# A change to a kernel

A Trainium2 kernel in raw Bass. Each change is traced through the code before it is run; then its result is given, and at the end why.

## The inputs

From the reference program:

~~~python
D_MODEL = 1024
BATCH = 1
SEQ = 256
DEPTH = 2
D_FF = 2816
FFN_HALF = 0.5
DN_HEAD_DIM = 128
DN_HEADS = D_MODEL // 128
DN_WIDTH = DN_HEADS * DN_HEAD_DIM
DN_CONV = 4
DN_CHUNK = 64
SB_HEAD_DIM = 128
SB_HEADS = D_MODEL // 128
SB_WIDTH = SB_HEADS * SB_HEAD_DIM
SB_BLOCK = 128
IN_SIZES = (3 * DN_WIDTH, DN_WIDTH, DN_HEADS, DN_HEADS, SB_WIDTH, SB_WIDTH, SB_WIDTH, D_MODEL, D_MODEL)
N_IN = 4 * DN_WIDTH + 2 * DN_HEADS + 3 * SB_WIDTH + 2 * D_MODEL
RMS_EPS = 1e-6
L2_EPS = 1e-6
HEAD_DIM = 64
MLA_HEADS = 6
MLA_NOPE = 64
MLA_ROPE = 32
MLA_V = 64
MLA_Q_RANK = 256
MLA_KV_RANK = 128
ROPE_THETA = 10000.0
MLA_Q_BLOCK = 128
MOBA_HEADS = 6
MOBA_BLOCK = 256
MOBA_TOPK = 3
MOBA_Q_CHUNK = 32
DIL_PATTERNS = ((128, 1), (512, 4), (2048, 16))
DIL_GROUP_HEADS = 4
DIL_HEADS = DIL_GROUP_HEADS * len(DIL_PATTERNS)
N_ALIBI = DIL_HEADS + MOBA_HEADS
N_BRANCHES = 3
NORM_EPS = 1e-6
NEG_INF = -1e30
MLA_IN = MLA_Q_RANK + MLA_KV_RANK + MLA_ROPE
MLA_OUT = MLA_HEADS * MLA_V
def setup_inputs(seed=0):
    out = dict(first_inputs(seed))
    for name, value in second_inputs(seed + 1).items():
        if name != "x":
            out[name + "_2"] = value
    return out
def setup_inputs(seed=0):
    import zlib
    import numpy as np
    out = dict(_drawn_inputs(seed))
    spreads = {}
    factors = {'ffn1_norm_2': 8.0,
     'mix_norm_2': 8.0,
     'q_norm_2': 8.0,
     'kv_norm_2': 8.0,
     'ffn2_norm_2': 8.0,
     'final_norm_2': 5.171}
    for name, (base, spread) in spreads.items():
        noise = np.random.default_rng([zlib.crc32(name.encode()), seed]).standard_normal(out[name].shape)
        drawn = base * np.exp(spread * noise) if base else spread * noise
        out[name] = jnp.asarray(drawn.astype(out[name].dtype))
    for name, factor in factors.items():
        out[name] = (out[name] * factor).astype(out[name].dtype)
    return out
~~~

## The kernel

This version passes the check below. Parts that the changes do not touch are left out, as marked.

~~~python
from contextlib import ExitStack
import numpy as np
import concourse.bass as bass
from concourse import mybir
F32 = mybir.dt.float32
F32R = mybir.dt.float32r
ACT = mybir.ActivationFunctionType
ALU = mybir.AluOpType
AX = mybir.AxisListType
ds = bass.ds
P = 128
D = 1024
KC = D // P
T = 256
# ... lines 15 to 18 left out
ITEM = 2048
RING = 3
FFN_ITEMS = 3 * UNITS
EPS = 1e-6
NEG = -1e30
HEADS = 8
def const_table():
    j = np.arange(P)[:, None]
    i = np.arange(P)[None, :]
    parts = {
        "ident": (i == j),
        "ones": np.ones((P, P)),
        "triu": (j <= i),
        "decay_mask": np.where(j <= i, 0.0, NEG),
# ... lines 33 to 39 stand in the diff
    ang = np.zeros((P, T), np.float32)
    ang[64:80] = ang[80:96] = inv[:, None] * pos[None, :]
    parts["cos"] = np.cos(ang)
    parts["sin"] = np.sin(ang)
    turn = np.zeros((P, 96))
    for m in range(64, 80):
        turn[m + 16, m] = -1.0
        turn[m, m + 16] = 1.0
    parts["turn"] = turn
    q = np.arange(P)[:, None]
    tiles = [(0, 0), (1, 0), (1, 1)]
    dist = np.concatenate([(P * a + q) - (P * b + i) for a, b in tiles], axis=1).astype(np.float64)
    parts["causal"] = np.where(dist >= 0, 0.0, NEG)
    parts["all"] = np.where(dist >= 0, -dist, NEG)
# ... lines 54 to 56 left out
    at, where = 0, {}
# ... lines 58 to 92 left out
        self.base, self.loads, self.items, self.before = base, list(loads), items, before
# ... lines 94 to 121 left out
def build(nc, a, consts_dram, out_dram):
    where = const_table()[1]
    ncol = max(b for _, b in where.values())
    with ExitStack() as ctx:
        top = [(nc.sbuf_base + 63) // 64 * 64]
        def put(name, shape, dt=F32, at=None):
            here = top[0] if at is None else at
            t = nc.alloc_sbuf_tensor_at(name, [P] + shape, dt, offset=here)
            size = 4 * int(np.prod(shape))
            if at is None:
                top[0] = (here + size + 63) // 64 * 64
            assert here + size <= nc.sbuf_usable_end, (name, here + size, nc.sbuf_usable_end)
            return t
# ... lines 135 to 163 left out
        C = {k: consts[:, lo:hi] for k, (lo, hi) in where.items()}
        ident, ones = C["ident"], C["ones"]
        bank = [ctx.enter_context(nc.psum_tensor(f"bank{b}", [P, 512], F32)) for b in range(8)]
        pair = [b[:, :].rearrange("p (c t) -> p c t", c=2) for b in bank]
        def sem(name):
            return ctx.enter_context(nc.semaphore(name))
        s_const = sem("identity_loaded")
        s_xhalf = [sem(f"x_half{n}_loaded") for n in range(2)]
        s_first = sem("first_rows_loaded")
        s_first_hi = sem("first_rows_hi")
        s_first_lo = sem("first_rows_lo")
        s_gains = sem("gains_loaded")
        s_rest = sem("rest_loaded")
        s_setup = sem("setup_done")
        s_gain = sem("gain_loaded")
        s_xg = sem("x_times_gain")
# ... lines 180 to 185 stand in the diff
        s_used = sem("item_used")
        s_down = sem("way_down")
        s_x = sem("x_updated")
        s_sq = sem("squares")
        s_base = sem("mean_square_part")
        s_root = sem("root_ready")
        s_rstd = sem("rstd_ready")
        s_xhi = sem("normed_hi")
        s_xlo = sem("normed_lo")
        s_gact = sem("gate_activated")
        s_gu = sem("gate_up_first_tokens")
        s_hid = [sem(f"hidden_ready{t}") for t in range(NT)]
        s_hT = sem("hidden_transposed")
# ... lines 199 to 207 left out
        n_gains, n_rest = 4 + 2, 3
# ... lines 209 to 214 left out
        def tok(c):
            return slice(P * c, P * c + P)
        def bc(ap, n):
            return ap.unsqueeze(2).to_broadcast([P, ap.shape[1], n])
        def over(ap, n):
            return ap.unsqueeze(1).to_broadcast([P, n, ap.shape[1]])
        def rows(w):
            return w.rearrange("(k p) n -> p k n", p=P)
        def cols(w, at, n=256):
# ... lines 224 to 226 left out
        def bring(sp, slot, dst, src, free=None):
            sp.lower_val(src.offset * 4)
            if free is not None:
                sp.wait_ge(s_lo, free)
            sp.dma_start(dst, src).then_inc(loaded[slot], 16)
# ... lines 232 to 241 left out
        def product(pe, out, a_hi, a_lo, b_hi, b_lo, start, stop, check=False):
            pe.matmul(out, a_hi, b_hi, start=start, stop=False, skip_group_check=check)
            pe.matmul(out, a_hi, b_lo, start=False, stop=False, skip_group_check=check)
            return pe.matmul(out, a_lo, b_hi, start=False, stop=stop, skip_group_check=check)
        def first_tokens(pe, p, q):
            for t in range(NT):
                for j in range(2):
# ... lines 249 to 252 left out
                    for kc in range(KC):
# ... lines 254 to 257 left out
                        mm = product(pe, pair[j][:, t, 0:n], xn_hi[:, kc, tok(t)], xn_lo[:, kc, tok(t)],
# ... lines 259 to 288 left out
        def half(n):
            return slice(512 * n, 512 * n + 512)
        def turned_x(order, c):
            t, n = order[c]
            s = slice(4 * n, 4 * n + 4)
# ... lines 294 to 301 left out
        def update_dve(dve, q, c, order, done, scale):
# ... lines 303 to 307 left out
            dve.scalar_tensor_tensor(out=x[:, t, half(n)], in0=bank[2 * t + n][:, :], scalar=scale,
                                     in1=x[:, t, half(n)], op0=ALU.mult, op1=ALU.add).then_inc(s_x, 1)
            dve.drain()
# ... lines 311 to 314 left out
        def gain_dve(dve, q, c, order):
# ... lines 316 to 318 left out
            dve.tensor_tensor(xg[:, c, :], x[:, t, half(n)], gain[:, half(n)], ALU.mult).then_inc(s_xg, 1)
        def low_dve(dve, q, c, order):
            src, hi, lo = turned_x(order, c)
            dve.wait_ge(s_xhi, 4 * q + (c + 1))
            dve.tensor_tensor(lo, src, hi.bitcast(F32), ALU.subtract).then_inc(s_xlo, 1)
        def high_act(act, q, c, order):
            src, hi, _ = turned_x(order, c)
            act.wait_ge(s_xT, 4 * q + (c + 1))
            act.activation(hi, src, ACT.Copy).then_inc(s_xhi, 1)
        def square_act(act, q, t, updates):
            act.wait_ge(s_x, 4 * q + updates)
            act.activation(squared[:, t, :], x[:, t, :], ACT.Square, accum_out=squares[:, t:t + 1])
            act.drain()
# ... lines 332 to 334 left out
        def turn_pe(pe, q, c, order):
            pe.wait_ge(s_xg, 4 * q + (c + 1))
            t, n = order[c]
            for k in range(4):
                mm = pe.transpose(b4[2 * t + n][:, k, :], xg[:, c, P * k:P * k + P], ident)
# ... lines 340 to 356 left out
        def first_ffn_act(act, p):
# ... lines 358 to 369 left out
            root_act(act, slice(0, NT))
# ... lines 371 to 392 left out
        def to_ffn_act(act, q, p):
# ... lines 394 to 408 left out
            root_act(act, slice(0, NT))
# ... lines 410 to 431 left out
            if q == 1:
                turn_vecs_pe(pe)
            turn_pe(pe, q, 0, BY_ROWS)
            turn_pe(pe, q, 1, BY_ROWS)
        def turn_vecs_pe(pe):
            pe.wait_ge(s_gains, 16 * n_gains)
            for b in range(4):
                n = ROWS1 if b < 2 else ROWS2
                mm = pe.transpose(bank[7][:, P * b:P * b + n], vrows[0:n, b, :], ident[0:n, 0:n])
            mm.then_inc(s_vT, 1)
        def vecs_dve(dve):
            dve.wait_ge(s_vT, 1)
            for b in range(4):
# ... lines 445 to 450 stand in the diff
            act.activation(squared[:, t, half(n)], x[:, t, half(n)], ACT.Square,
                           accum_out=squares[:, c:c + 1]).then_inc(s_sq, 1)
            act.drain()
        def token_root_act(act, q, t):
            act.wait_ge(s_base, NT * (q // 3) + (t + 1))
            act.activation(root[:, t:t + 1], squares[:, 2 * t + 1:2 * t + 2], ACT.Sqrt, bias=mean_square[:, t:t + 1],
                           scale=1.0 / D).then_inc(s_root, 1)
        def to_mixer_act(act, q, p):
            split_hi(act, p, 0)
            split_hi(act, p, 1)
            act.activation(warm[:, :], eps_col[:, 0:1], ACT.Sqrt)
            chunk_square_act(act, q, 0)
            chunk_square_act(act, q, 1)
# ... lines 464 to 472 left out
        def mean_square_dve(dve, q, t):
            dve.wait_ge(s_sq, mixers(q) + (2 * t + 1))
            dve.tensor_scalar(mean_square[:, t:t + 1], squares[:, 2 * t:2 * t + 1], 1.0 / D, EPS, ALU.mult,
                              ALU.add).then_inc(s_base, 1)
        def scaled_gain_dve(dve, q, t):
# ... lines 478 to 481 left out
            dve.drain()
            for n in range(2):
                dve.scalar_tensor_tensor(out=xg[:, 2 * t + n, :], in0=x[:, t, half(n)], scalar=rstd[:, t:t + 1],
                                         in1=gain[:, half(n)], op0=ALU.mult, op1=ALU.mult).then_inc(s_xg, 1)
# ... lines 486 to 503 left out
        def ffn_sp(sp, p, f, gain_row, gate_w, gate_at, up_w, up_at, down_w):
            bring_gain(sp, p, gain_row)
            def gate_up(slot, u, h, j):
                dst = raw[slot][:, :].rearrange("p (k s n) -> p k s n", k=4, s=2)
                k = slice(4 * h, 4 * h + 4)
# ... lines 509 to 512 left out
            if f == 0:
                dst = raw[0][:, :].rearrange("p (k s n) -> p k s n", k=4, s=2)
                for k, signal in ((slice(0, 2), s_first), (slice(2, 4), loaded[0])):
# ... lines 516 to 528 left out
        def ffn_pe(pe, p, q, f):
# ... lines 530 to 555 left out
            def turn_hidden(u, par):
                for t in range(NT):
                    pe.wait_ge(s_hid[t], f * UNITS + (u + 1))
                for kk in range(2):
                    for t in range(NT):
                        mm = pe.transpose(bank[6 + par][:, 256 * kk + P * t:256 * kk + P * t + P],
                                          hidden[:, t, P * kk:P * kk + P], ident)
# ... lines 563 to 598 left out
        def ffn_act(act, p, q, f):
# ... lines 600 to 608 left out
            def hi_hidden(u, par):
                act.wait_ge(s_hT, f * UNITS + (u + 1))
                act.activation(hid_hi[par][:, :, :], pair[6 + par], ACT.Copy).then_inc(s_hhi, 1)
# ... lines 612 to 636 left out
        def ffn_dve(dve, p, q, f):
# ... lines 638 to 641 left out
            def hide(u, t):
                dve.wait_ge(s_gact, (f * UNITS + u) * 2 + (t + 1))
                dve.scalar_tensor_tensor(out=hidden[:, t, :], in0=bank[gate_bank(u) + t][:, 256:512], scalar=rstd[:, t:t + 1],
                                         in1=gate_act[:, t, :], op0=ALU.mult, op1=ALU.mult).then_inc(s_hid[t], 1)
            def lo_hidden(u, par):
                dve.wait_ge(s_hhi, f * UNITS + (u + 1))
                dve.tensor_tensor(hid_lo[par][:, :, :], pair[6 + par], hid_hi[par][:, :, :].bitcast(F32),
# ... lines 649 to 707 left out
        sq_ = put("sb_qT", [HEADS, T], at=shared + 24576)
        sk_ = put("sb_kT", [HEADS, T], at=shared + 32768)
# ... lines 710 to 733 left out
        w1 = qT[:, :, 0:P]
        o_sq = [put(f"o_sq{c}", [HEADS, P], at=shared + 16384 + 4096 * c) for c in range(NT)]
        oa_hi = put("oa_hi", [KC, T], F32R, at=shared + 24576)
        oa_lo = put("oa_lo", [KC, T], F32R, at=shared + 32768)
        sticks = [put("stick0", [2, 384], at=gain_at), put("stick1", [2, 384], at=shared + 86016)]
        small_at = shared + 89088
        small = {}
        for name, n in (("u", 16), ("absu", 16), ("softp", 16), ("graw", 8), ("gcum", 8), ("key", 8),
                        ("lnss", 8), ("ninv", 8), ("negc", 8), ("kend", 8), ("ssk", 8), ("ssq", 8), ("sso", 8),
                        ("rso", 8), ("alog_e", 8), ("egc", 8)):
            small[name] = put("sm_" + name, [2, n], at=small_at)
            small_at += 8 * n
        sb_ss = put("sb_sums", [4], at=small_at)
# ... lines 747 to 753 stand in the diff
        s_read = sem("proj_read_act")
        s_readv = sem("proj_read_dve")
        s_tap = sem("conv_first_tap")
        s_conv = sem("conv_done")
        s_silu = sem("conv_silu")
        s_kqt = sem("kq_turned")
        s_ksq = sem("kq_squares")
        s_kss = sem("kq_sums")
        s_sm_d = sem("gates_dve")
        s_sm_a = sem("gates_act")
        s_sm_p = sem("gates_pe")
        s_bat = sem("ba_turned")
        s_gt = sem("log_rows")
# ... lines 767 to 799 left out
        s_sp = sem("stick_softplus")
# ... lines 801 to 833 left out
        def bring_phase(sp, p, parts, before=None):
            for j, (kind, arg) in enumerate(p.items):
# ... lines 836 to 838 left out
                for dst, src in parts(kind, arg, raw[j % RING]):
                    bring(sp, j % RING, dst, src, free)
# ... lines 841 to 865 left out
        def store_l(sp, l, G):
            sp.wait_ge(s_la, l * 4 + (2 * G + 2))
            g = slice(4 * G, 4 * G + 4)
            sp.dma_start(l_dram.rearrange("p (c h) n -> p c h n", c=NT)[:, :, g, :], Mi[:, :, g, :]).then_inc(s_ld, 16)
        def load_blocks(sp, l):
            sp.wait_ge(s_ld, 32 * l + 32)
            sp.wait_ge(s_qd, l * 2 + 2)
            for b in range(4):
                s = slice(32 * b, 32 * b + 32)
                sp.dma_start(Ed[16 * b:16 * b + 16, :, :],
                             l_dram[s, :, s].rearrange("j s i -> s j i")).then_inc(s_blk, 16)
        def store_inverses(sp, l):
            sp.wait_ge(s_zero, 32)
            sp.wait_ge(s_solve, l * 2 + 1)
            for b in range(3):
                s, x_ = slice(32 * b, 32 * b + 32), slice(16 * b, 16 * b + 16)
# ... lines 882 to 884 left out
            for b in range(4):
                s, x_ = slice(32 * b, 32 * b + 32), slice(16 * b, 16 * b + 16)
# ... lines 887 to 892 left out
        def mixer1_pe(pe, pm, po, q, l):
            pe.wait_ge(s_rest, 16 * n_rest)
            first_tokens(pe, pm, q)
            for j in range(2, N1):
                kind, slot = KINDS1[j], j % RING
                if kind == "a":
                    by_tiles(pe, pm, j, pair[4], oa_hi, oa_lo, s_oalo, l * 4)
# ... lines 900 to 904 left out
                if kind == "ba":
                    mm = features(pe, slot, pair[j % 2][0:16, :, :], xn_hi, xn_lo, n=16, m=16)
                elif kind in ("sbq", "sbk", "sbv", "z"):
                    mm = tokens(pe, slot, pair[j % 2], xn_hi, xn_lo)
                elif kind == "b":
                    mm = features(pe, slot, pair[j % 2], ob_hi, ob_lo)
                else:
                    mm = features(pe, slot, pair[j % 2], xn_hi, xn_lo)
# ... lines 913 to 941 left out
        def turn_kq_pe(pe, l, n):
            src = (kT, qT)[n // 4]
# ... lines 944 to 947 left out
            for c in range(NT):
                for h in range(2):
                    mm = pe.transpose(b4[KQ_BANK[n % 2]][:, 2 * c + h, :], src[:, 2 * i + h, tok(c)], ident)
            mm.then_inc(s_kqt, 1)
        def turn_ba_pe(pe, l):
            wait_read(pe, l, BA0)
            for c in range(NT):
                mm = pe.transpose(bank[6][:, 64 + 16 * c:80 + 16 * c], ba_rows[0:16, tok(c)], ident[0:16, 0:16])
            mm.then_inc(s_bat, 1)
        def delta_gates_pe(pe, l):
            pe.wait_ge(s_sm_d, l * 3 + 2)
            g = small["graw"][:, :, :]
            pe.matmul(bank[6][:, 0:16], C["triu"], g, start=True, stop=True)
# ... lines 961 to 983 left out
        def turn_v_pe(pe, l, i):
# ... lines 985 to 989 left out
            for h in range(2):
                for c in range(NT):
                    mm = pe.transpose(b4[6][:, 2 * h + c, :], vT[:, 2 * i + h, tok(c)], ident)
            mm.then_inc(s_vt, 1)
        def turn_sb_pe(pe, l, n):
# ... lines 995 to 997 left out
            else:
                pe.wait_ge(s_la, l * 4 + 2)
            for h in range(2):
                for t in range(NT):
                    mm = pe.transpose(b4[5][:, 2 * h + t, :], sb_tok[n % 2][:, t, P * h:P * h + P], ident)
            mm.then_inc(s_sbt, 1)
        def stick_bank(r, i):
            return bank[(6, 3)[r % 2] + i]
        def stick_scores_pe(pe, l, r):
            pe.wait_ge(s_sbr, l * 8 + (2 * r + 2))
            if r < 2:
                pe.wait_ge((s_r, s_la)[r], l * 4 + 4)
            else:
# ... lines 1011 to 1017 stand in the diff
            for i in range(2):
                b, w = stick_bank(r, i), sticks[r % 2][:, i, :]
# ... lines 1020 to 1029 stand in the diff
            for i in range(2):
                h, b, w = 2 * r + i, stick_bank(r, i), sticks[r % 2][:, i, :]
                pe.wait_ge(s_w, l * 8 + (h + 1))
                v = sv[:, :, P * h:P * h + P]
                pe.matmul(b[:, 0:256], v[:, 0, :], w[:, 0:256], start=True, stop=False, skip_group_check=True)
                pe.matmul(b[:, 128:256], v[:, 1, :], w[:, 256:384], start=False, stop=True,
                          skip_group_check=True).then_inc(s_pv, 1)
        def small_blocks(b, m):
            return bank[b][:, :].rearrange("p (c h n) -> p c h n", c=512 // (HEADS * m), h=HEADS)
        def delta_pe(pe, l, step):
            a0, d0 = l * 5, l * 4
            every = [(c, h) for c in range(NT) for h in range(HEADS)]
            def eight(banks, lhs, rhs, start=True, stop=True):
                for h in range(HEADS):
# ... lines 1044 to 1064 left out
            if step == 2:
# ... lines 1066 to 1071 left out
                for h in range(HEADS):
                    mm = pe.transpose(b4[(2, 5)[h // 4]][:, h % 4, :], kT[:, h, tok(0)], ident)
# ... lines 1074 to 1103 left out
            if step == 11:
                for g in range(2):
                    pe.wait_ge(s_on, l * 2 + (g + 1))
                    for h in range(4 * g, 4 * g + 4):
                        for c in range(NT):
                            mm = pe.transpose(b4[(6, 7, 2, 3)[h // 2]][:, 2 * (h % 2) + c, :],
                                              (zs_first if h < 4 else zs)[:, c, P * h:P * h + P], ident)
                    mm.then_inc(s_oat, 1)
        def out1_pe(pe, po, l):
            for i in range(1, 4):
                pe.wait_ge(s_lo, po.base + (i + START))
                features(pe, (i - 1) % RING, pair[4 + i], oa_hi, oa_lo).then_inc(s_used, 1)
            wait_read(pe, l, GA0 + 3)
            return out_pe(pe, po, 3, s_mlo, l * 4, (2, 2, 1, 1, 1, 1))
        def mixer1_act(act, pm, po, q, l):
            act.wait_ge(s_rest, 16 * n_rest)
# ... lines 1120 to 1128 left out
            for j, (kind, arg) in enumerate(pm.items):
# ... lines 1130 to 1149 left out
                b = pair[j % 2]
# ... lines 1151 to 1188 left out
                if j == GB0 + 3:
                    act.drain()
# ... lines 1191 to 1200 left out
        def delta_gates_act(act, l):
# ... lines 1202 to 1204 left out
            act.drain()
            act.activation(small["softp"][:, :, :], small["absu"][:, :, :], ACT.Exp, scale=-1.0)
            act.drain()
# ... lines 1208 to 1225 left out
        def stick_logs_act(act, l, r):
            both = sticks[r % 2]
# ... lines 1228 to 1232 left out
            act.drain()
            act.activation(both[:, :, :], both[:, :, :], ACT.Exp, scale=-1.0)
            act.drain()
            act.activation(both[:, :, :], both[:, :, :], ACT.Ln, bias=eps_col[:, 2:3]).then_inc(s_ln, 1)
        def stick_weights_act(act, l, r):
            for i in range(2):
                act.wait_ge(s_R, l * 8 + (2 * r + i + 1))
                act.activation(sticks[r % 2][:, i, :], stick_bank(r, i)[:, 0:384], ACT.Exp).then_inc(s_w, 1)
# ... lines 1241 to 1288 left out
        def mixer1_dve(dve, pm, po, q, l):
            dve.wait_ge(s_rest, 16 * n_rest)
            for j, (kind, arg) in enumerate(pm.items):
# ... lines 1292 to 1320 left out
                if kind == "b":
# ... lines 1322 to 1325 left out
                    dve.tensor_tensor(gate_b[:, 2 * i:2 * i + 2, :], pair[j % 2], gate_b[:, 2 * i:2 * i + 2, :],
                                      ALU.mult).then_inc(s_readv, 1)
# ... lines 1328 to 1339 left out
        def conv_dve(dve, l, j):
            i = [x for x in range(N1) if KINDS1[x] in "kqv"].index(j)
            src, acc = pair[j % 2], conv_acc[i % 2]
            dve.wait_ge(s_tap, l * 12 + (i + 1))
            for back in range(1, 4):
                for c in range(2):
                    ins = dve.scalar_tensor_tensor(
                        out=acc[:, c, back:T], in0=src[:, c, 0:T - back], scalar=conv_weight(l, i, back, c),
                        in1=acc[:, c, back:T], op0=ALU.mult, op1=ALU.add)
                if back < 3:
                    dve.drain()
            ins.then_inc(s_conv, 1)
        def kq_sums_dve(dve, l, n):
            dst = small[("ssk", "ssq")[n // 4]][:, :, 2 * (n % 4):2 * (n % 4) + 2]
            dve.wait_ge(s_ksq, l * 8 + (n + 1))
            dve.tensor_reduce(dst, kq_sq[:, :, :].rearrange("p (c h) n -> p c h n", c=NT), AX.X,
                              ALU.add).then_inc(s_kss, 1)
        def delta_gates_dve(dve, l, j):
            ba = bank[6][:, 64:96].rearrange("p (c h) -> p c h", c=2)
            if j == 6:
                dve.wait_ge(s_bat, l + 1)
                dve.tensor_scalar(small["u"][:, :, 0:HEADS], ba[:, :, 0:HEADS], -1.0, None, ALU.mult)
                dve.tensor_tensor(small["u"][:, :, HEADS:2 * HEADS], ba[:, :, HEADS:2 * HEADS],
                                  dta[:, 0, l:l + 1, :].to_broadcast([P, 2, HEADS]), ALU.add).then_inc(s_sm_d, 1)
            if j == 8:
                dve.wait_ge(s_sm_a, l * 2 + 1)
                dve.scalar_tensor_tensor(out=small["softp"][:, :, :], in0=small["u"][:, :, :], scalar=0.0,
                                         in1=small["absu"][:, :, :], op0=ALU.max, op1=ALU.add)
                dve.drain()
                dve.scalar_tensor_tensor(out=small["graw"][:, :, :], in0=small["softp"][:, :, HEADS:2 * HEADS],
                                         scalar=-1.0, in1=small["alog_e"][:, 0:1, :].to_broadcast([P, 2, HEADS]),
                                         op0=ALU.mult, op1=ALU.mult).then_inc(s_sm_d, 1)
                dve.tensor_tensor(small["lnss"][:, :, :], small["ninv"][:, :, :], small["softp"][:, :, 0:HEADS],
                                  ALU.add)
            if j == 10:
                dve.wait_ge(s_sm_p, l + 1)
                dve.tensor_copy(small["gcum"][:, :, :], bank[6][:, 0:16].rearrange("p (c h) -> p c h", c=2))
                dve.drain()
                dve.tensor_tensor(small["key"][:, :, :], small["gcum"][:, :, :], small["lnss"][:, :, :], ALU.add)
                dve.drain()
                dve.tensor_tensor(small["kend"][:, :, :], bank[6][:, 16:32].rearrange("p (c h) -> p c h", c=2),
                                  small["key"][:, :, :], ALU.subtract).then_inc(s_sm_d, 1)
            if j == 14:
                dve.wait_ge(s_sm_a, l * 2 + 2)
                dve.tensor_scalar(small["negc"][:, :, :], small["egc"][:, :, :], -1.0, None, ALU.mult)
        def logs_dve(dve, l, p):
            G, c = p // 2, p % 2
            dve.wait_ge(s_gb, l * 4 + (p + 1))
            for h in range(4):
                ins = dve.scalar_tensor_tensor(out=De[p % 2][:, h, :], in0=b4[2][:, h, :],
                                               scalar=small["key"][:, c, 4 * G + h:4 * G + h + 1], in1=C["decay_mask"],
                                               op0=ALU.subtract, op1=ALU.add)
            ins.then_inc(s_dm, 1)
        def l_and_attention_dve(dve, l, p):
# ... lines 1394 to 1396 left out
            for i in range(2):
                o, h, d = key_products(p, i), slice(4 * G + 2 * i, 4 * G + 2 * i + 2), De[p % 2][:, 2 * i:2 * i + 2, :]
                dve.tensor_tensor(Mi[:, c, h, :], o[:, :, 0, :], d, ALU.mult)
                ins = dve.tensor_tensor(At[:, c, h, :], o[:, :, 1, :], d, ALU.mult)
            ins.then_inc(s_la, 1)
        def rhs_dve(dve, l, i):
            dve.wait_ge(s_vt, l * 4 + (i + 1))
            for h in range(2):
                n = 2 * i + h
                ins = dve.tensor_tensor(vT[:, n, :].rearrange("p (c n) -> p c n", c=NT), b4[6][:, 2 * h:2 * h + 2, :],
                                        bc(small["ninv"][:, :, n], P), ALU.mult)
            ins.then_inc(s_r, 1)
        def sb_sums_dve(dve, l, n):
            dve.wait_ge(s_sbsq, l * 8 + (n + 1))
            dve.tensor_reduce(sb_ss[:, :], sb_sq[:, :, :], AX.X, ALU.add).then_inc(s_sbss, 1)
        def sb_scale_dve(dve, l, j, n):
            dve.wait_ge(s_sbroot, l * 8 + (n + 1))
            dve.reciprocal(sb_rn[:, :], sb_root[:, :])
            dve.drain()
            if n >= 2:
                dve.wait_ge(s_sbt, l * 8 + (n - 1))
            dve.tensor_tensor(sb_tok[n % 2][:, :, :].rearrange("p t (h n) -> p (t h) n", h=2), b4[j % 2],
                              bc(sb_rn[:, :], P), ALU.mult).then_inc(s_readv, 1)
        def sb_ready_dve(dve, l, n):
            r, is_k = n // 2, n % 2
            dst = (sq_, sk_)[is_k][:, 2 * r:2 * r + 2, :]
            col = (V_SBQ, V_SBK)[is_k]
            dve.wait_ge(s_sbt, l * 8 + (n + 1))
            dve.tensor_scalar(dst, pair[5], vecs[0][:, l, col:col + 1], float(P) ** 0.5 if is_k else 1.0, ALU.mult,
                              ALU.mult).then_inc(s_sbr, 1)
        def stick_softplus_dve(dve, l, r):
            dve.wait_ge(s_ln, l * 4 + (r + 1))
# ... lines 1429 to 1439 stand in the diff
                dve.wait_ge(s_obhi, l * 8 + (h + 1))
                dve.tensor_tensor(ob_lo[:, h, :], stick_bank(r, i)[:, 0:256], ob_hi[:, h, :].bitcast(F32),
                                  ALU.subtract).then_inc(s_oblo, 1)
        def delta_dve(dve, l, step):
            def wait_pe(n):
                dve.wait_ge(s_dnp, l * 10 + n)
            if step == 1:
                wait_pe(L5B)
                out = small_blocks(5, 32)
                dve.tensor_scalar(Ti[32:64, :, :, 0:32], out[32:64], -1.0, None, ALU.mult)
                dve.tensor_scalar(Ui[0:32, :, :, 32:64], out[0:32], -1.0, None, ALU.mult)
                dve.tensor_scalar(Ui[64:96, :, :, 96:128], out[64:96], -1.0, None, ALU.mult).then_inc(s_dnd, 1)
            if step == 2:
                wait_pe(K0T)
                for i in range(2):
                    ins = dve.tensor_tensor(kT[:, 4 * i:4 * i + 4, tok(0)], b4[(2, 5)[i]],
                                            bc(small["kend"][:, 0, 4 * i:4 * i + 4], P), ALU.mult)
                ins.then_inc(s_dnd, 1)
            if step == 3:
                wait_pe(L6B)
                for c in range(NT):
                    ins = dve.tensor_scalar(Ui[0:64, c, :, 64:128], small_blocks(3 + c, 64)[0:64, 0], -1.0, None,
                                            ALU.mult)
                ins.then_inc(s_dnd, 1)
            if step == 6:
                wait_pe(KS)
                for h in range(HEADS):
                    r1 = vT[:, h, tok(1)]
                    ins = dve.scalar_tensor_tensor(out=r1, in0=b4[(3, 4)[h // 4]][:, h % 4, :],
                                                   scalar=small["negc"][:, 1, h:h + 1], in1=r1,
                                                   op0=ALU.mult, op1=ALU.add)
                ins.then_inc(s_dnd, 1)
            if step == 8:
                dve.wait_ge(s_osq, l * 4 + 4)
                dve.tensor_scalar(small["rso"][:, :, :], small["ssq"][:, :, :], P * EPS, P * EPS * EPS, ALU.mult, ALU.add)
                for c in range(NT):
                    dve.tensor_reduce(small["sso"][:, c, :], o_sq[c][:, :, :], AX.X, ALU.add)
                dve.drain()
                dve.scalar_tensor_tensor(out=small["rso"][:, :, :], in0=small["sso"][:, :, :], scalar=1.0 / P,
                                         in1=small["rso"][:, :, :], op0=ALU.mult, op1=ALU.add).then_inc(s_oss, 1)
            if step == 9:
                dve.wait_ge(s_oroot, l + 1)
                dve.reciprocal(small["rso"][:, :, :], small["sso"][:, :, :])
                dve.drain()
                wait_read(dve, l, Z[3])
                for g in range(2):
                    for h in range(4 * g, 4 * g + 4):
                        for c in range(NT):
                            o = b4[((2, 5), (3, 4))[c][h // 4]][:, h % 4, :]
                            z = (zs_first if h < 4 else zs)[:, c, P * h:P * h + P]
                            ins = dve.scalar_tensor_tensor(out=z, in0=o, scalar=small["rso"][:, c, h:h + 1], in1=z,
                                                           op0=ALU.mult, op1=ALU.mult)
                    ins.then_inc(s_on, 1)
            if step == 11:
                out_gain = vecs[0][:, l, V_DN_OUT:V_DN_OUT + 1]
                for i in range(4):
                    dve.wait_ge(s_oat, l * 2 + (i // 2 + 1))
                    src, s = pair[(6, 7, 2, 3)[i]], slice(2 * i, 2 * i + 2)
                    dve.tensor_scalar(oa_hi[:, s, :], src, out_gain, None, ALU.mult)
                    dve.drain()
                    dve.scalar_tensor_tensor(out=oa_lo[:, s, :], in0=src, scalar=out_gain,
                                             in1=oa_hi[:, s, :].bitcast(F32), op0=ALU.mult,
                                             op1=ALU.subtract).then_inc(s_oalo, 1)
        def out1_dve(dve, pm, po, l):
            split_lo(dve, po, 2)
            for i in range(4):
                s = slice(2 * i, 2 * i + 2)
# ... lines 1507 to 1511 left out
                dve.tensor_tensor(gate_a[:, s, :], pair[4 + i], gate_a[:, s, :], ALU.mult)
                dve.drain()
                dve.tensor_tensor(gate_b[:, s, :], gate_a[:, s, :], gate_b[:, s, :], ALU.add).then_inc(s_mg, 1)
# ... lines 1515 to 1523 left out
        def mixer1_pool(pool, l):
            for p in range(4):
# ... lines 1526 to 1529 left out
                pool.tensor_tensor(gt[p % 2][:, :, :], over(C["triu"], 4),
                                   bc(small["graw"][:, c, 4 * G:4 * G + 4], P), ALU.mult).then_inc(s_gt, 1)
            for G in range(2):
# ... lines 1533 to 1535 left out
                pool.tensor_tensor(qd, qd, egb[:, :, :], ALU.mult).then_inc(s_qd, 1)
            solve_pool(pool, l)
        def solve_pool(pool, l):
# ... lines 1539 to 1542 left out
            pool.drain()
            pool.memset(flat[:, 0:1024:33], 1.0)
            pool.drain()
            for j in range(31):
# ... lines 1547 to 1549 left out
                pool.tensor_tensor(t, Ed[0:n, j, j + 1:32].unsqueeze(2).to_broadcast([n, m, k]),
                                   Xd[0:n, j, 0:k].unsqueeze(1).to_broadcast([n, m, k]), ALU.mult)
                pool.drain()
                ins = pool.tensor_tensor(below, below, t, ALU.subtract)
                if j < 30:
                    pool.drain()
            ins.then_inc(s_solve, 1)
            pool.drain()
# ... lines 1558 to 1564 left out
        qm = put("mla_q", [6, T], at=shared + 55296)
# ... lines 1566 to 1570 left out
        S = put("scores", [3, 384], at=shared + 79872)
# ... lines 1572 to 1595 left out
        s_turn = sem("turned_pe")
        s_rope = sem("rope_done")
# ... lines 1598 to 1602 left out
        s_F = sem("unit_copied")
# ... lines 1604 to 1613 left out
        MOB0, CKV, DIL0, UQ, UKV, GATE0 = (KINDS2.index(k) for k in ("mob", "ckv", "dil", "uq", "kv", "gate"))
# ... lines 1615 to 1618 left out
        def wait_bank2(pe, l, j):
            former = max(i for i in range(j) if bank2(i) == bank2(j) and i not in (UQ, UKV))
            pe.wait_ge(s2_read, l * READ2 + sum(1 for i in range(former + 1) if i not in (UQ, UKV)))
# ... lines 1622 to 1625 left out
        def unit_plan():
# ... lines 1627 to 1631 left out
            for h in range(6):
                units.append((UKV + 2 + h, [(qm[0:96, h, :], km[0:96, h, :], 64 * h, "causal", 1.0)], o_mla, h // 2))
            for i in range(4):
# ... lines 1635 to 1640 left out
                units.append((UKV + 8 + i, heads, o_dil, i // 2))
# ... lines 1642 to 1662 left out
                return [(v[:, 0:3, :], cols(a["w_br_mla_2"][l], at)), (v[:, 3:6, :], cols(a["w_br_moba_2"][l], at)),
                        (v[:, 6:8, :], cols(a["w_br_dil_2"][l], at))]
            bring_phase(sp, pm, proj)
            bring_phase(sp, po, way_out)
        def scores_pe(pe, l, n):
            if n:
                pe.wait_ge(s_B, l * 16 + n)
            if n in (6, 8):
                pe.wait_ge(s_rope, l * 4 + (2 if n == 6 else 4))
            for b, (q, k, _, _, _) in enumerate(units[n][1]):
                if b == 2 and n > 12:
                    pe.wait_ge(s_F8, l * 4 + (n - 12))
                pe.matmul(bank[3 + b][:, 0:P], q[:, 0:P], k[:, 0:P], start=True, stop=True)
                mm = pe.matmul(bank[3 + b][:, P:384], q[:, P:T], k[:, 0:T], start=True, stop=True)
# ... lines 1677 to 1684 stand in the diff
                tiles = range(8)
            for k in tiles:
                mm = pe.transpose(turned_tile(k), S[:, k // 3, P * (k % 3):P * (k % 3) + P], ident)
            mm.then_inc(s_E, 1)
        def values_pe(pe, l, n):
            _, heads, _, _ = units[n]
            lo = 64 * (n % 2)
            if n >= 2 and n % 2 == 0:
                pe.wait_ge(s_L, l * 8 + n // 2)
            pe.wait_ge(s_F, l * 16 + (n + 1))
            for b, (_, _, v, _, _) in enumerate(heads):
                last = b == len(heads) - 1
                pe.matmul(bank[7][lo:lo + 64, 0:T], v2[:, 0, v:v + 64], PT[:, b, 0:T], start=(b == 0), stop=False,
                          skip_group_check=True)
                mm = pe.matmul(bank[7][lo:lo + 64, P:T], v2[:, 1, v:v + 64], PT[:, b, T:384], start=False, stop=last,
                               skip_group_check=True)
            mm.then_inc(s_G, 1)
        def exp_act(act, l, n):
            k = len(units[n][1])
            act.wait_ge(s_B, l * 16 + (n + 1))
            act.activation(S[:, 0:k, 0:P], S[:, 0:k, 0:P], ACT.Exp, bias=nmax[:, 0:1], accum_out=den[:, 0:1])
            act.activation(S[:, 0:k, P:384], S[:, 0:k, P:384], ACT.Exp, bias=nmax[:, 1:2],
                           accum_out=den[:, 1:2]).then_inc(s_C, 1)
        def copy_act(act, l, n):
            if n < 12:
# ... lines 1710 to 1726 left out
        def max_dve(dve, l, n):
# ... lines 1728 to 1731 left out
            for b, (_, _, _, table, slope) in enumerate(heads):
                dve.scalar_tensor_tensor(out=S[:, b, :], in0=C[table], scalar=float(slope), in1=bank[3 + b][:, 0:384],
                                         op0=ALU.mult, op1=ALU.add)
            dve.drain()
            axis = AX.X if k == 1 else AX.XY
            cut = (lambda s: S[:, 0, s]) if k == 1 else (lambda s: S[:, 0:k, s])
            dve.tensor_reduce(nmax[:, 0:1], cut(slice(0, P)), axis, ALU.max, negate=True)
            dve.tensor_reduce(nmax[:, 1:2], cut(slice(P, 384)), axis, ALU.max, negate=True).then_inc(s_B, 1)
        def probs_dve(dve, l, n):
# ... lines 1741 to 1743 left out
            dve.drain()
            dve.tensor_scalar(S[:, 0:k, 0:P], S[:, 0:k, 0:P], rden[:, 0:1], None, ALU.mult)
            dve.tensor_scalar(S[:, 0:k, P:384], S[:, 0:k, P:384], rden[:, 1:2], None, ALU.mult).then_inc(s_D, 1)
        def mixer2_pe(pe, pm, po, q, l):
            first_tokens(pe, pm, q)
            for j, (kind, _) in enumerate(MIX2):
# ... lines 1750 to 1766 left out
                        for n in unit_at(j - 2):
                            values_pe(pe, l, n)
                for n in unit_at(j - 1):
                    transposes_pe(pe, l, n)
                for n in unit_at(j):
                    scores_pe(pe, l, n)
                if j == CKV + 2:
                    pe.wait_ge(s_lsq, l + 1)
                    pe.matmul(bank[5][:, 0:T], ones, lsq[:, 0, :], start=True, stop=False)
                    pe.matmul(bank[5][:, 0:T], ones, lsq[:, 1, :], start=False, stop=True)
                    pe.matmul(bank[5][:, T:2 * T], ones, lsq[:, 2, :], start=True, stop=True).then_inc(s_lss, 1)
                if j == UKV + 1:
                    turn = C["turn"][0:96, :]
# ... lines 1780 to 1786 stand in the diff
            n = 128 if kind == "mv2" else 256
            hi, lo = slot_view(w_hi[slot], KC, n), slot_view(w_lo[slot], KC, n)
            out = pair[b][:, half, 0:n] if kind in ("mv", "mv2", "dv") else pair[b][:, half, :]
            for kc in range(KC):
                if kind in ("mv", "mv2", "dv"):
                    tk = slice(P * half, P * half + P)
                    mm = product(pe, out, xn_hi[:, kc, tk], xn_lo[:, kc, tk], hi[:, kc, :], lo[:, kc, :],
                                 kc == 0, kc == KC - 1)
                else:
                    at = 64 if kind == "ckv" and half else P * half
                    mm = product(pe, out, hi[:, kc, at:at + P], lo[:, kc, at:at + P], xn_hi[:, kc, :],
                                 xn_lo[:, kc, :], kc == 0, kc == KC - 1)
            return mm
        UP_BANK = (3, 4, 5, 6, 7, 3)
        def up_q_pe(pe, l):
            slot = UQ % RING
            pe.wait_ge(s_llo, l + 1)
            for i in range(3):
                for hh in range(2):
                    for kc in range(2):
                        at = 576 * kc + 96 * (2 * i + hh)
                        mm = product(pe, pair[UP_BANK[i]][:, hh, :], w_hi[slot][:, at:at + P], w_lo[slot][:, at:at + P],
                                     c_hi[:, kc, :], c_lo[:, kc, :], kc == 0, kc == 1)
                mm.then_inc(s_used if i == 2 else s_up, 1)
        def up_kv_pe(pe, l):
            slot = UKV % RING
            for i in range(3):
# ... lines 1814 to 1817 left out
                for hh in range(2):
                    at = P * (2 * i + hh)
                    mm = product(pe, pair[UP_BANK[3 + i]][:, hh, :], w_hi[slot][:, at:at + P], w_lo[slot][:, at:at + P],
                                 c_hi[:, 2, :], c_lo[:, 2, :], True, True)
                mm.then_inc(s_up, 1)
            for t in range(NT):
                pe.wait_ge(s_upr, l * 8 + (t + 2))
                w = [x_[slot][:, 0:768].rearrange("p (h n) -> p h n", h=6)[:, :, 64:128] for x_ in (w_hi, w_lo)]
                tk = slice(P * t, P * t + P)
# ... lines 1827 to 1829 left out
        def mixer2_act(act, pm, po, q, l):
            for j, (kind, _) in enumerate(MIX2):
                b = pair[bank2(j)]
                if kind == "uq":
                    for i in range(3):
# ... lines 1835 to 1838 left out
                        act.activation(qm[:, 2 * i:2 * i + 2, :], pair[UP_BANK[i]], ACT.Copy).then_inc(s_upr, 1)
                elif kind == "kv":
                    for i in range(3):
                        act.wait_ge(s_up, l * 6 + (i + 3))
                        act.activation(km[:, 2 * i:2 * i + 2, :], pair[UP_BANK[3 + i]], ACT.Copy).then_inc(s_upr, 1)
# ... lines 1844 to 1893 left out
                    sigmoid_act(act, j - (N2 - 3))
            out2_act(act, po, l)
        def mixer2_dve(dve, pm, po, q, l):
            for j, (kind, _) in enumerate(MIX2):
                for n in unit_at(j - 2):
                    if n % 2:
                        out_lo_dve(dve, l, n)
                if j == UKV + 1:
                    for i in range(2):
                        rope_dve(dve, l, i)
                for n in unit_at(j):
                    max_dve(dve, l, n)
                    probs_dve(dve, l, n)
                if j + 3 < N2:
# ... lines 1908 to 1916 stand in the diff
                    dve.drain()
                    for i in range(3):
                        ins = dve.scalar_tensor_tensor(out=latent[:, i, :], in0=latent[:, i, :],
                                                       scalar=vecs[1][:, l, V_QN + i:V_QN + i + 1], in1=linv[:, i // 2, :],
                                                       op0=ALU.mult, op1=ALU.mult)
                    ins.then_inc(s_lat, 1)
                if j == CKV + 4:
                    dve.wait_ge(s_lhi, l + 1)
# ... lines 1925 to 1935 stand in the diff
            ins = dve.tensor_tensor(t, t, turned[0:96, 0:m, :], ALU.add)
            dve.drain()
            if i == 0:
                ins = dve.tensor_copy(km[64:96, :, :], kr[64:96, :].unsqueeze(1).to_broadcast([32, 6, T]))
            ins.then_inc(s_rope, 1)
        def out2_pe(pe, po, l):
            outs = ((o_mla, 0, 3), (o_mob, 3, 3), (o_dil, 6, 2))
            for j in range(4):
                pe.wait_ge(s_lo, po.base + (j + 1 + START))
                if j >= 2:
                    pe.wait_ge(s2_mg, l * 4 + (j - 1))
                if j == 0:
                    pe.wait_ge(s_L, l * 8 + 8)
                if j == 1:
                    pe.wait_ge(s2_read, l * READ2 + READ2)
                for b, ((hi, lo), k0, k) in enumerate(outs):
                    mm = features(pe, j % RING, pair[BR_BANKS[j][b]], hi, lo, k=k, off=256 * k0)
# ... lines 1953 to 1955 left out
        def sigmoid_act(act, j):
            gate = gates2[:, :, :].rearrange("p (i k) t -> p i (k t)", i=3)[:, :, 2 * T * j:2 * T * j + 2 * T]
            act.drain()
            act.activation(gate, gate, ACT.Sigmoid).then_inc(s2_gate, 1)
        def out2_act(act, po, l):
            sigmoid_act(act, 3)
            for j in range(6):
                split_hi(act, po, j + 3)
                if j < 4:
                    s = slice(2 * j, 2 * j + 2)
                    act.wait_ge(s2_mg, l * 4 + (j + 1))
                    act.activation(xn_hi[:, s, :], merged2[:, s, :], ACT.Copy).then_inc(s2_mhi, 1)
        def out2_dve(dve, po, l):
            for j in range(4):
                s = slice(2 * j, 2 * j + 2)
# ... lines 1971 to 1973 left out
                for i in range(3):
                    dve.tensor_tensor(p[i][:, :, :], pair[BR_BANKS[j][i]],
                                      gates2[:, KC * i + 2 * j:KC * i + 2 * j + 2, :], ALU.mult)
                dve.drain()
                dve.tensor_tensor(p[0][:, :, :], p[0][:, :, :], p[1][:, :, :], ALU.add)
                dve.drain()
                dve.tensor_tensor(merged2[:, s, :], p[0][:, :, :], p[2][:, :, :], ALU.add).then_inc(s2_mg, 1)
# ... lines 1981 to 2011 left out
        def bring_small(sp):
# ... lines 2013 to 2021 left out
            rest = slice(P, where["causal"][0])
            sp.dma_start(consts[:, rest], consts_dram[:, rest]).then_inc(s_rest, 16)
            for i, name in enumerate(("dn_dt_bias", "dn_a_log")):
                sp.dma_start(dta[:, i, :, :], W[name].partition_broadcast(P)).then_inc(s_rest, 16)
# ... lines 2026 to 2089 left out
        def _(dve):
# ... lines 2091 to 2110 left out
            def scaled_dve(t):
                dve.wait_ge(s_root, roots(last_norm) + (t + 1))
                dve.reciprocal(rstd[:, t:t + 1], root[:, t:t + 1]).then_inc(s_rstd, 1)
                dve.drain()
                dve.tensor_scalar(xg[:, 2 * t + 1, :], xg[:, 2 * t + 1, :], rstd[:, t:t + 1], None,
                                  ALU.mult).then_inc(s_y, 1)
# ... lines 2117 to 2129 left out
        def _(pool):
            pool.wait_ge(s_rest, 16 * n_rest)
# ... lines 2132 to 2144 left out
~~~

## The check

Each version is built for the chip and then run in the instruction-level simulator with its race detector on. The run must end, and the outputs must be finite and agree with the reference within bounds. A version can fail by a data race, a semaphore race, a deadlock, NaN or inf, wrong values, a read of memory that it has not written, or a refusal by the build. The simulator fills memory that was never written with NaN and refuses most reads of bytes that still belong to an earlier tile.

## Change 1, to the kernel above

~~~diff
--- before.py
+++ after.py
@@ -33,7 +33,6 @@
         "neg_tri": -1.0 * (j >= i),
         "neg_ones": -np.ones((P, P)),
         "sb_neg": np.where(j < i, 0.0, NEG),
-        "sb_mask": (j < i),
     }
     pos = np.arange(T, dtype=np.float32)
     inv = (10000.0 ** (-np.arange(0, 32, 2, dtype=np.float32) / 32)).astype(np.float32)
@@ -180,6 +179,7 @@
         s_xT = sem("x_transposed")
         s_vT = sem("vecs_transposed")
         s_vecs = sem("vecs_ready")
+        s_masks = sem("masks_ready")
         loaded = [sem(f"slot{s}_loaded") for s in range(RING)]
         s_hi = sem("item_hi")
         s_lo = sem("item_lo")
@@ -445,6 +445,9 @@
                 n = ROWS1 if b < 2 else ROWS2
                 ins = dve.tensor_copy(vecs[b // 2][:, b % 2, 0:n], bank[7][:, P * b:P * b + n])
             ins.then_inc(s_vecs, 1)
+            dve.wait_ge(s_rest, 16 * n_rest)
+            dve.tensor_copy(ident_r[:, :], ident)
+            dve.tensor_copy(neg_r[:, :], C["sb_neg"]).then_inc(s_masks, 1)
         def chunk_square_act(act, q, c):
             t, n = BY_ROWS[c]
             act.wait_ge(s_x, 4 * q + (c + 1))
@@ -747,7 +750,9 @@
         sb_root = put("sb_root", [4], at=small_at + 32)
         sb_rn = put("sb_rnorm", [4], at=small_at + 64)
         ba_rows = put("ba_rows", [T], at=small_at + 128)
-        assert small_at + 128 + 1024 <= nc.sbuf_usable_end - 256
+        ident_r = put("ident_r", [P], F32R, at=small_at + 128 + 1024)
+        neg_r = put("stick_mask_r", [P], F32R, at=small_at + 128 + 1536)
+        assert small_at + 128 + 2048 <= nc.sbuf_usable_end - 256
         l_dram = nc.dram_tensor("l_t_scratch", [P, NT * HEADS, P], F32, kind="Internal").ap()
         t_dram = nc.dram_tensor("inv_scratch", [P, NT * HEADS, 64], F32, kind="Internal").ap()
         u_dram = nc.dram_tensor("inv_t_scratch", [P, NT * HEADS, P], F32, kind="Internal").ap()
@@ -1011,7 +1016,11 @@
                 pe.wait_ge(s_oblo, l * 8 + (2 * r - 2))
             for i in range(2):
                 h, b = 2 * r + i, stick_bank(r, i)
-                pe.matmul(b[:, 0:256], sk_[:, h, 0:P], sq_[:, h, :], start=True, stop=False, skip_group_check=True)
+                if l == 0 and r == 0:
+                    pe.wait_ge(s_masks, 1)
+                pe.matmul(b[:, :].rearrange("p (a n) -> p a n", a=4)[:, 0:3:2, :], ident_r[:, :],
+                          over(neg_r[:, :], 2), start=True, stop=False, skip_group_check=True)
+                pe.matmul(b[:, 0:256], sk_[:, h, 0:P], sq_[:, h, :], start=False, stop=False, skip_group_check=True)
                 pe.matmul(b[:, 256:384], sk_[:, h, P:T], sq_[:, h, P:T], start=False, stop=False,
                           skip_group_check=True).then_inc(s_z, 1)
         def stick_sums_pe(pe, l, r):
@@ -1020,10 +1029,8 @@
                 pe.wait_ge(s_sp, l * 8 + (2 * r + i + 1))
                 for out, m, src in ((slice(0, 256), "neg_tri", w[:, 0:256]),
                                     (slice(128, 256), "neg_ones", w[:, 256:384]),
-                                    (slice(256, 384), "neg_tri", w[:, 256:384]),
-                                    (slice(0, 128), "ident", C["sb_neg"][:, 0:P]),
-                                    (slice(256, 384), "ident", C["sb_neg"][:, 0:P])):
-                    mm = pe.matmul(b[:, out], C[m], src, start=False, stop=(m == "ident"), skip_group_check=True)
+                                    (slice(256, 384), "neg_tri", w[:, 256:384])):
+                    mm = pe.matmul(b[:, out], C[m], src, start=False, stop=True, skip_group_check=True)
                 mm.then_inc(s_R, 1)
         def stick_out_pe(pe, l, r):
             wait_read(pe, l, SBV[r])
@@ -1429,11 +1436,7 @@
             for i in range(2):
                 w = sticks[r % 2][:, i, :]
                 dve.scalar_tensor_tensor(out=w, in0=stick_bank(r, i)[:, 0:384], scalar=0.0, in1=w,
-                                         op0=ALU.max, op1=ALU.add)
-            dve.drain()
-            for i in range(2):
-                w = sticks[r % 2][:, i, :].rearrange("p (a n) -> p a n", a=3)[:, 0:3:2, :]
-                dve.tensor_tensor(w, w, over(C["sb_mask"][:, 0:P], 2), ALU.mult).then_inc(s_sp, 1)
+                                         op0=ALU.max, op1=ALU.add).then_inc(s_sp, 1)
         def stick_out_dve(dve, l, r):
             for i in range(2):
                 h = 2 * r + i
@@ -1677,8 +1680,6 @@
             mm.then_inc(s_A, 1)
         def transposes_pe(pe, l, n):
             pe.wait_ge(s_D, l * 16 + (n + 1))
-            if n == 6:
-                pe.wait_ge(s_rope, l * 4 + 4)
             tiles = range(3 * len(units[n][1]))
             if n >= 12:
                 pe.transpose(turned_tile(8), S[:, 2, 2 * P:3 * P], ident).then_inc(s_E8, 1)
@@ -1780,7 +1781,7 @@
                     pe.wait_ge(s_upr, l * 8 + 8)
                     pe.matmul(bank[3][0:96, 0:T], turn, kr[0:96, :], start=True, stop=True).then_inc(s_turn, 1)
                     for i in range(3):
-                        pe.matmul(bank[4 + i][0:96, :], turn, qm[0:96, 2 * i:2 * i + 2, :], start=True,
+                        pe.matmul(bank[TURN_BANK[1 + i]][0:96, :], turn, qm[0:96, 2 * i:2 * i + 2, :], start=True,
                                   stop=True).then_inc(s_turn, 1)
             return out2_pe(pe, po, l)
         def project2(pe, kind, slot, b, half):
@@ -1908,9 +1909,8 @@
                     split_lo(dve, pm, j + 3)
                 else:
                     split_lo(dve, po, j + 3 - N2)
-                if j == UKV + 2:
-                    for i in range(2, 4):
-                        rope_dve(dve, l, i)
+                if j in (UKV + 1, UKV + 2):
+                    rope_dve(dve, l, j - UKV + 1)
                 if j == CKV + 2:
                     dve.wait_ge(s_lroot, l + 1)
                     dve.reciprocal(linv[:, :, :], lroot[:, :, :])
@@ -1925,11 +1925,12 @@
                     dve.tensor_tensor(c_lo[:, :, :], latent[:, :, :], c_hi[:, :, :].bitcast(F32),
                                       ALU.subtract).then_inc(s_llo, 1)
             return out2_dve(dve, po, l)
+        TURN_BANK = (3, 4, 5, 7)
         def rope_dve(dve, l, i):
             dve.wait_ge(s_turn, l * 4 + (i + 1))
             m = 1 if i == 0 else 2
             t = kr[0:96, :].unsqueeze(1) if i == 0 else qm[0:96, 2 * i - 2:2 * i, :]
-            src = pair[3 + i][0:96, 0:m, :]
+            src = pair[TURN_BANK[i]][0:96, 0:m, :]
             dve.tensor_tensor(turned[0:96, 0:m, :], src, over(C["sin"], m)[0:96], ALU.mult)
             dve.tensor_tensor(t, t, over(C["cos"], m)[0:96], ALU.mult)
             dve.drain()
~~~

### Trace

1. The diff, hunk by hunk.
- Constant table: `sb_mask` is removed, so the table narrows by 128 columns (512 bytes per partition).
- New semaphore `s_masks`.
- `vecs_dve`: a wait on `s_rest`, then copies into `ident_r` and `neg_r`; the second copy increments `s_masks`.
- SBUF: `ident_r` and `neg_r`, `[P]` F32R, 512 bytes each, after `ba_rows`; the assert grows by 1024.
- `stick_scores_pe`: a new masking matmul opens each bank's group, and the q.k matmul becomes `start=False`.
- `stick_sums_pe`: the two `ident` matmuls go, and `stop` becomes True on all three left.
- `stick_softplus_dve`: the mask multiply and its drain go; `s_sp` moves to the first op.
- `transposes_pe`: the wait `s_rope >= 4l+4` at n=6 goes.
- Turn matmuls and `rope_dve`: banks 3,4,5,6 become 3,4,5,7. Rope 2 moves to iteration UKV+1; rope 3 stays at UKV+2.

2. Masking matmul shapes. `b` viewed as four blocks of 128, sliced `0:3:2`, gives blocks 0 and 2, columns 0:128 and 256:384. The moving operand is `neg_r` repeated twice, [P,2,128], 256 columns. The stationary operand is `ident_r`, [P,128]. Output [P,2,128] fp32 lies in one 2 KiB bank. Both operands are F32R, the type `product` already feeds from `xn_hi`. A broadcast on a read is only a zero step. The operands are legal.

3. Do the written bits survive the new order? By the Trainium skill's PSUM page, `first_mm` clears the whole bank in the written quadrants and sets bits only on addressed columns of a strided output. After the mask, bits are set on 0:128 and 256:384 and clear on 128:256. The q.k matmul over 0:256 without start adds on 0:128 and overwrites 128:256, setting its bits. The matmul over 256:384 adds to the mask. The later sums then add everywhere. Every column gets exactly its terms, once.

4. Does masking before the softplus change values? out[j,i] = `neg_r[j,i]`, the same as the removed `ident` matmul gave. At a masked place z is about -1e30. The printed chain is exp(-|z|) = 0, then Ln with bias `eps_col[:, 2:3]`. The lines that fill that column and the absolute value are left out; the softplus form needs 1 there, so Ln gives 0. Then max(z,0)+0 = 0, exactly what multiplying by `sb_mask` gave. At unmasked places zero is added. Off-diagonal block 128:256 (keys 0, tokens 1) gets no mask, as before. `stick_weights_act` takes exp(-1e30 + sums) = 0. F32R rounding of -1e30 is harmless, and zero times it is finite.

5. `s_sp` count: two increments per r, one per i, against `8l + 2r+i+1`. r=0: 1,2; r=3: 7,8. Same totals. Increment i now follows the read of bank i and the write of `w_i`, and the sums for i touch only that bank and stick. The removed drain stood between two ops on the same `w`; that second op is gone, so nothing needs it. `stop` carries no effect on silicon.

6. Who writes `ident_r` and `neg_r` before the read? `vecs_dve` copies both, and the increment sits on the second copy of an in-order engine. PE waits `s_masks >= 1` at l=0, r=0; later reads follow in PE order. The source `sb_neg` lies between `ident` and `causal`, inside `rest = slice(P, where["causal"][0])`, and `s_rest >= 48` covers three DMAs. `ident` is loaded under `s_const`; DVE's `s_vT` wait follows PE transposes that read `ident`, so PE must already have waited for it.

7. Can the new `s_rest` wait deadlock? Both `mixer1_dve` and `mixer1_pe` begin with the same wait. The call site of `vecs_dve` is left out; PE turns the vectors at q=1, just before the mixer. The `s_rest` DMAs in `bring_small` show no wait in the printed lines. No cycle is visible.

8. Place of the new tiles. Small tiles: 48 + 104 = 152 entries, times 8 = 1216, so `small_at` ends at shared+90304. `ba_rows` is shared+90432 to 91456; `ident_r` to 91968; `neg_r` to 92480. Would a mixer-2 tile overwrite them before a later mixer 1? `scores` is shared+79872 to 84480. The other mixer-2 tiles are mostly left out, as is `shared` itself. Net growth is 1024 minus the 512 that the table gives back, if the table lies below `shared`. The total cannot be formed.

9. Removed constant: the only printed reader of `sb_mask` is removed too. Others go by name through `C`, so the shift is followed.

10. Turn banks. PE waits `s_upr >= 8l+8` before the turns. Counts: 3 query copies, 3 key copies, and two more. `UP_BANK[4]` is 7, and its reader is the ACT copy into `km`, inside that count. So bank 7 is free of the up projection when the turn writes it. Earlier values outputs in bank 7 must have been cleared before `up_kv_pe` used it; that wait stands in lines left out.

11. Rope indices: at UKV+1, `j-UKV+1` = 2; at UKV+2, 3. Each rope runs once. Rope 2 waits `s_turn >= 4l+3`, met by turns issued at PE iteration UKV+1. `turned` is reused after rope's printed drain following its last read. No deadlock follows: PE's turns wait only on ACT copies.

12. Consumers of the ropes. Unit 6 (head 0) and 7 (head 1) need ropes 0 and 1: `s_rope >= 4l+2` at n=6. Unit 8 needs rope 2 and waits `4l+4`. Heads 4,5 come after. Scores(6) writes bank 3, whose rope-0 read is covered.

13. Removed wait: it kept transposes(6) off the bank rope 3 read, bank 6 before. Rope 3 now reads bank 7, so the transposes no longer need it if `turned_tile` avoids bank 7 (its lines are left out; values output there, so it should). Rope 2 reads bank 5, issued on DVE at UKV+1 ahead of max(6), and transposes(6) waits on `s_D` of unit 6. DVE order covers it.

14. Does anything keep values(6) off bank 7 while rope 3 reads it? Values(6) is issued at UKV+4, ahead of scores(8) and its full `s_rope` wait. It waits `s_L >= 8l+3` and `s_F >= 16l+7`. `s_F` comes from ACT's copy of unit 6. Probs(6) precedes rope 3 on DVE, so `s_D` alone does not cover it. If ACT issues exp(7) before that copy, exp(7)'s wait `s_B >= 16l+8` needs max(7), at DVE UKV+3, after rope 3's drain, and the read is covered. The ACT loop order is in lines left out, as are the waits of the projection at UKV+4. This stays open as a possible race, not a shown one.

15. Weighing. The stick mask rewrite closes on bits, values and counts. What remains is bank 7 between rope 3 and values(6), then tile overlap beyond `ba_rows`. No printed line shows a failure. The riskiest new access is the masking matmul's partial write, closed by the `start=False` q.k matmul over 0:256, which overwrites the clear columns. The forecast is a pass, with a data race on bank 7 as the main alternative.

Verdict before the run: it passes the check (chance of passing: 62 in 100).

### Result

The version failed with a data race.

~~~text
PsumBankConflict: PSUM bank conflict (core 0): PE WRITE(bank7) and the earlier DVE READ(bank7) both use PSUM bank 7, partitions 0-31, and nothing orders them: the earlier instruction is DVE instruction #1116 and engine PE is only synchronized with DVE instructions through #1114.
Prior Instruction I-19387 : DVE TensorTensor wait:S[turned_pe]>=4 out=[dt.float32@turned_156_set:[[512, 96], [1, 512]]] in=[dt.float32@bank7_set:[[512, 96], [1, 512]], dt.float32@consts_50_set+1152:[[3424, 96], [0, 2], [1, 256]]] op=AluOpType.mult 
Current Instruction I-10159 :  PE Matmult wait:S[unit_copied]>=7 out=[dt.float32@bank7_set:[[512, 64], [1, 256]]] in=[dt.float32@probs_t_158_set:[[1152, 128], [1, 256]], dt.float32@values2_145_set:[[3072, 128], [1, 64]]] start_tensor_calc=True stop_tensor_calc=False tile_size=(128, 64) tile_position=(0, 0) 
~~~

## Trying a fix

Step 14 found this fault. `S[unit_copied]>=7` is the `s_F` wait of `values_pe` at l=0, n=6, and DVE #1116 behind `S[turned_pe]>=4` is rope 3. PE is synchronized only through #1114, so values(6) needs `s_rope >= 4l+4`.

~~~diff
--- before.py
+++ after.py
@@ -1689,4 +1689,6 @@
             mm.then_inc(s_E, 1)
         def values_pe(pe, l, n):
+            if n == 6:
+                pe.wait_ge(s_rope, l * 4 + 4)
             _, heads, _, _ = units[n]
             lo = 64 * (n % 2)
~~~

Rope 3's final increment follows its bank 7 read, so the wait orders values(6) after it in each layer. Rope 3 stands at DVE UKV+2, before PE's UKV+4. The version before waited for the same count one iteration sooner, so a new deadlock is unlikely. Transposes(6) stay free of the wait. Left-out writers of bank 7 and a tile overlap past `ba_rows` remain possible second faults. Chance of passing: 88 in 100.

The patched version passed the check.

The run confirms that values(6) needed the wait: the same check passes, and a chip was not used. The patch cures the fault, since `s_rope` reaches `4l+4` only after rope 3's bank 7 read, and it keeps the whole change. It gives up the overlap of rope 3 with values(6) and with the PE work queued behind. No printed line shows another place to mend.

## Why change 1 failed

A semaphore wait on PE also orders what PE issues later. The deleted wait in `transposes_pe` at n=6 therefore also put `values_pe` of the same unit after rope 3. Rope 3 then read bank 6, so bank 7 did not need that order. The change removed the order and moved the read to bank 7, which values(6) writes.

The Trainium skill's PSUM page says that a TensorE write and a VectorE read together in one bank and quadrant raise `PSUM_COLLISION` and can return wrong data. On a chip the two could collide where they overlap in time (not run).

The trace in hindsight. Step 14 reached the exact pair and then left it "as a possible race, not a shown one". It had already established that values(6) precedes the full `s_rope` wait of scores(8) and that `s_D` does not cover rope 3. What it leaned on was a hypothetical ACT order in which exp(7) comes before the copy of unit 6. No printed line supports that order, and the run shows that no such link reaches PE.

Step 13 is incomplete. It asked only whether `transposes_pe` still needed the removed wait, and judged that it did not because rope 3 had left bank 6. The diff shows two edits together: one deletes the wait, the other makes bank 7, which `values_pe` writes, need it.

Step 15 then named bank 7 as the main alternative but forecast a pass, treating "No printed line shows a failure" as if it were an ordering. The mask, bit and `s_sp` counts of steps 3 to 5 recount correctly, and the patched version passes with them untouched.

To carry over. When a change moves a PSUM read to another bank and drops a wait in the same edit, list the accesses of the new bank by other engines, in the quadrants that the read covers. For each one, name the order that keeps it before or after the read. That order may be the access's own wait, a wait earlier on its engine, or a chain through other engines.
